# A change to a kernel

A Trainium2 kernel in Tile for eight cores. Each change is traced through the code before it is run; then its result is given, and at the end why.

## The inputs

From the reference program:

~~~python
D_MODEL = 1024
BATCH = 1
SEQ = 512
DEPTH = 2
DEC_BATCH = 1
DEC_SEQ = 256
PAST_LEN = 128
GRID_W = 64
HEAD_DIM = 64
D_FF = 2752
NORM_EPS = 1e-6
ROPE_THETA = 10000.0
Q_BLOCK = 128
NA_HEADS = 8
NA_WIN_ROWS = 8
NA_WIN_COLS = 16
MLA_HEADS = 8
MLA_Q_RANK = 384
MLA_KV_RANK = 256
MLA_NOPE_DIM = 64
MLA_ROPE_DIM = 32
MLA_V_DIM = 64
GQA_HEADS = 16
GQA_KV_HEADS = 4
N_EVEN = (DEPTH + 1) // 2
N_ODD = DEPTH // 2
NA_WIDTH = NA_HEADS * HEAD_DIM
AB_IN_WIDTH = 3 * NA_WIDTH + MLA_Q_RANK + MLA_KV_RANK + MLA_ROPE_DIM
AB_OUT_WIDTH = NA_WIDTH + MLA_HEADS * MLA_V_DIM
C_OUT_WIDTH = GQA_HEADS * HEAD_DIM
C_IN_WIDTH = C_OUT_WIDTH + 2 * GQA_KV_HEADS * HEAD_DIM
kernel_name = "hybrid_grid_encoder_na_mla_gqa"
_drawn_inputs = setup_float32
def setup_float32(seed: int = 0) -> dict:
    key = jax.random.key(0)
    ks = jax.random.split(key, 24)
    def dense(k, shape, fan_in):
        return jax.random.normal(k, shape, jnp.float32) * (fan_in ** -0.5)
    def gain(k, shape):
        return 1.0 + 0.02 * jax.random.normal(k, shape, jnp.float32)
    return {
        "x_prompt": jax.random.normal(ks[0], (BATCH, SEQ, D_MODEL), jnp.float32),
        "x_sample": jax.random.normal(ks[1], (DEC_BATCH, DEC_SEQ, D_MODEL), jnp.float32),
        "norm_ffn1": gain(ks[2], (DEPTH, D_MODEL)),
        "ffn1_wg": dense(ks[3], (DEPTH, D_MODEL, D_FF), D_MODEL),
        "ffn1_wu": dense(ks[4], (DEPTH, D_MODEL, D_FF), D_MODEL),
        "ffn1_wd": dense(ks[5], (DEPTH, D_FF, D_MODEL), D_FF),
        "norm_mix": gain(ks[6], (DEPTH, D_MODEL)),
        "ab_w_in": dense(ks[7], (N_EVEN, D_MODEL, AB_IN_WIDTH), D_MODEL),
        "ab_na_bias": 0.02 * jax.random.normal(ks[8], (N_EVEN, NA_HEADS, 2 * NA_WIN_ROWS - 1, 2 * NA_WIN_COLS - 1), jnp.float32),
        "ab_q_norm": gain(ks[9], (N_EVEN, MLA_Q_RANK)),
        "ab_w_uq": dense(ks[10], (N_EVEN, MLA_Q_RANK, MLA_HEADS * (MLA_NOPE_DIM + MLA_ROPE_DIM)), MLA_Q_RANK),
        "ab_kv_norm": gain(ks[11], (N_EVEN, MLA_KV_RANK)),
        "ab_w_ukv": dense(ks[12], (N_EVEN, MLA_KV_RANK, MLA_HEADS * (MLA_NOPE_DIM + MLA_V_DIM)), MLA_KV_RANK),
        "ab_w_out": dense(ks[13], (N_EVEN, AB_OUT_WIDTH, D_MODEL), AB_OUT_WIDTH),
        "c_w_in": dense(ks[14], (N_ODD, D_MODEL, C_IN_WIDTH), D_MODEL),
        "c_q_norm": gain(ks[15], (N_ODD, HEAD_DIM)),
        "c_k_norm": gain(ks[16], (N_ODD, HEAD_DIM)),
        "c_w_out": dense(ks[17], (N_ODD, C_OUT_WIDTH, D_MODEL), C_OUT_WIDTH),
        "norm_ffn2": gain(ks[18], (DEPTH, D_MODEL)),
        "ffn2_wg": dense(ks[19], (DEPTH, D_MODEL, D_FF), D_MODEL),
        "ffn2_wu": dense(ks[20], (DEPTH, D_MODEL, D_FF), D_MODEL),
        "ffn2_wd": dense(ks[21], (DEPTH, D_FF, D_MODEL), D_FF),
        "final_norm": gain(ks[22], (D_MODEL,)),
    }
def setup_float32(seed=0):
    import zlib
    import numpy as np
    out = dict(_drawn_inputs(seed))
    spreads = {}
    factors = {'norm_ffn1': 4.479,
     'norm_mix': 8.0,
     'ab_na_bias': 8.0,
     'ab_q_norm': 8.0,
     'ab_kv_norm': 8.0,
     'c_q_norm': 8.0,
     'c_k_norm': 8.0,
     'norm_ffn2': 5.111,
     'final_norm': 2.825}
    for name, (base, spread) in spreads.items():
        noise = np.random.default_rng([zlib.crc32(name.encode()), seed]).standard_normal(out[name].shape)
        drawn = base * np.exp(spread * noise) if base else spread * noise
        out[name] = __import__('jax').numpy.asarray(drawn.astype(out[name].dtype))
    for name, factor in factors.items():
        out[name] = (out[name] * factor).astype(out[name].dtype)
    return out
def setup_inputs():
    return {k: jnp.asarray(v).astype(jnp.bfloat16) for k, v in setup_float32(0).items()}
~~~

## The kernel

This version passes the check below. Parts that the changes do not touch are left out, as marked.

~~~python
import numpy as np
import ml_dtypes
import concourse.bass as bass
from concourse import mybir
BF = mybir.dt.bfloat16
F32 = mybir.dt.float32
HF = mybir.dt.float16
RF = mybir.dt.float32r
I32 = mybir.dt.int32
ALU = mybir.AluOpType
ACTF = mybir.ActivationFunctionType
AX = mybir.AxisListType
EPS = 1e-6
KT = 8
DFF = 344
FT = [(0, 128), (128, 128), (256, 88)]
ORD = (2, 0, 1)
# ... lines 18 to 85 left out
class Tasks:
    LAT = {"P": 0.12, "D": 0.14, "A": 0.2, "X": 0.7, "Z": 0.0}
    def __init__(self, slots):
        self.now = 0.0
        self.tasks = []
        self.ev = {}
        self.engine = {e: 0.0 for e in self.LAT}
        self.free = {t: [0.0] * n for t, n in slots.items()}
        self.n = 0
    def spawn(self, prio, gen):
        self.n += 1
        self.tasks.append([prio, self.n, gen, self.now, ("Z", 0.0)])
    def sig(self, name, lat=0.0):
        self.ev[name] = self.now + lat
    def rel(self, tag, lat=0.0):
        self.free[tag].append(self.now + lat)
# ... lines 102 to 113 left out
    def run(self):
        while self.tasks:
            best = None
            for t in self.tasks:
                st = self._start(t)
# ... lines 119 to 121 left out
            now, t = best[0][0], best[1]
# ... lines 123 to 126 left out
            elif w[0] == "alt":
                d, back = min((max(t[3], self.engine[e]) + d, e) for e, d in w[1:])
                self.engine[back] = d
                now = d + self.LAT[back]
            elif not (isinstance(w, tuple) and w[0] == "w"):
                for e, d in [w] if isinstance(w, tuple) else w:
                    if e == "Z":
                        now += d
                    else:
                        now = max(now, self.engine[e]) + d
# ... lines 137 to 142 stand in the diff
                self.tasks.remove(t)
def _na_mask():
    m = np.zeros((128, 2, 40), np.float32)
    for b in range(2):
        for j in range(32):
            col = 32 * b + j
            st = min(max(col - 8, 0), 48)
            for u in range(40):
                k = 24 * b + u
                if not (st <= k < st + 16):
                    m[j::32, b, u] = NEG
    return m
def kernel(tc, ins, outs):
# ... lines 156 to 169 left out
    tpad = nc.dram_tensor("na_pad", [32, 15, 144], BF)
    from contextlib import ExitStack
    ET = mybir.EngineType
    with ExitStack() as es:
        W = es.enter_context(tc.tile_pool(name="w", bufs=1))
        WK = es.enter_context(tc.tile_pool(name="wk", bufs=2))
# ... lines 176 to 182 stand in the diff
        nc.sync.dma_start(out=x_nat[64:96, :], in_=ins["x_sample"][0])
        ident = W.tile([128, 128], BF, name="ident")
        nc.sync.dma_start(out=ident[:], in_=t_ident[:])
        g1_nat = W.tile([16, 128], BF, name="g1_nat")
        nc.scalar.dma_start(out=g1_nat[:], in_=ins["norm_ffn1"].rearrange("l (k p) -> (l k) p", p=128))
        wg, wu, wd = {}, {}, {}
        def ffn_views(i, l):
            wt = W.tile([128, 2 * KT * DFF + 3072], BF, name=f"wt{i}{l}", tag="wt", bufs=3)
            key = (i, l)
            wg[key] = wt[:, 0:KT * DFF].rearrange("p (k f) -> p k f", k=KT)
            wu[key] = wt[:, KT * DFF:2 * KT * DFF].rearrange("p (k f) -> p k f", k=KT)
            v = wt[:, 2 * KT * DFF:].rearrange("p (t d) -> p t d", t=3)
            wd[key] = [v[:, t] for t in range(3)]
            return v
        def load_gu(i, l, nm, dst, gate=None):
# ... lines 198 to 205 left out
        wsg = WK.tile([128, KT, DFF], BF, name="wsg", tag="rv0", bufs=1)
        wsu = WK.tile([128, KT, DFF], BF, name="wsu", tag="rv1", bufs=1)
        wsd = WK.tile([128, 3, 1024], BF, name="wsd", tag="rv2", bufs=1)
# ... lines 209 to 213 left out
        wg[1, 0], wu[1, 0] = (t[:, 0:KT * DFF].rearrange("p (k f) -> p k f", k=KT) for t in wr)
        wd[1, 0] = [wr[0][:, KT * DFF:], wr[1][:, KT * DFF:], wr2[:]]
# ... lines 216 to 222 left out
        for i, nm in enumerate(("c_q_norm", "c_k_norm")):
# ... lines 224 to 228 left out
        ones = W.tile([128, 128], BF, name="ones")
# ... lines 230 to 245 left out
        g_bias = W.tile([128, 2, 12, 40], BF, name="g_bias")
# ... lines 247 to 252 left out
        v_ml = [W.tile([128, 4, 128], HF, name="v_mlp"), W.tile([128, 2, 128], HF, name="v_mls")]
        v_g = []
        kvw = [[W.tile([128, 8, 40], F32, name=f"kvw{b}", tag=f"kvw{b}") for b in range(2)],
               [W.tile([128, 4, 40], F32, name=f"kvws{b}", tag=f"kvws{b}") for b in range(2)]]
        k_ml = [W.tile([128, 512], F32, name="k_mlp", tag="kq0"), W.tile([128, 256], F32, name="k_mls", tag="kq1")]
        k_g = []
        nc.vector.memset(b_sb[:], 0.0)
        for t in v_na[0] + v_na[1]:
            nc.vector.memset(t[:, :, 64:128], 0.0)
        for t in v_ml:
# ... lines 263 to 269 stand in the diff
        xT = [xa[:, c] for c in range(3)]
# ... lines 271 to 294 stand in the diff
        def t_load_mix0():
            yield ("w", ("H", 0, ORD[2]))
            nc.vector.tensor_copy(out=w_c[0:1, 0, 0:1], in_=H[ORD[2]][0][0][0:1, 0, 0:1].bitcast(F32))
# ... lines 298 to 324 left out
            nc.scalar.copy(out=w_uqa[:, :, 96:128], in_=w_uq[:, :, 64:96])
            for o in (64, 96):
                nc.vector.tensor_scalar(out=w_uqb[:, :, o:o + 16], in0=w_uq[:, :, 80:96], scalar1=-1.0, scalar2=None, op0=ALU.mult)
                nc.scalar.copy(out=w_uqb[:, :, o + 16:o + 32], in_=w_uq[:, :, 64:80])
            sig("w0", 0.5)
            yield ("A", 1.4)
            nc.scalar.copy(out=w_na[:], in_=wsn[:])
            sig("wn")
            yield ("X", 5.5)
            yield ("D", 1.14)
            for b in range(2):
# ... lines 336 to 342 stand in the diff
            nc.tensor.transpose(gp2[:], g_nat[:], ident[0:63, 0:63])
            nc.vector.tensor_copy(out=gT[:], in_=gp2[:])
            rel("sm")
            nc.vector.tensor_scalar(out=gT[:, 56:59], in0=gT[:, 56:59], scalar1=float((384 / 1024) ** 0.5 * 96 ** -0.5), scalar2=None, op0=ALU.mult)
            nc.vector.tensor_scalar(out=gT[:, 59:61], in0=gT[:, 59:61], scalar1=float((256 / 1024) ** 0.5), scalar2=None, op0=ALU.mult)
            nc.vector.tensor_scalar(out=gT[:, 61:62], in0=gT[:, 61:62], scalar1=0.125, scalar2=None, op0=ALU.mult)
        def t_load_rest():
            def gate(st, c):
                g = gates[st, c]
                return g.bitcast(F32) if st == 1 else g
            yield ("w", ("H", 1, ORD[2]))
# ... lines 354 to 375 left out
            qz.append(W.tile([128, 2, 512], HF, name="qzp", tag="kq0"))
            qz.append(W.tile([128, 2, 256], HF, name="qzs", tag="kq1"))
            v_g.append(W.tile([128, 4, 2, 128], HF, name="v_gp", tag="vp"))
            v_g.append(W.tile([128, 2, 2, 128], HF, name="v_gs", tag="vs"))
            k_g.append(W.tile([128, 512], HF, name="k_gp", tag="kvw0"))
            k_g.append(W.tile([128, 256], HF, name="k_gs", tag="kvws0"))
# ... lines 382 to 431 left out
        gtab, qz, gates = [], [], {}
        H, C, oTs = [None] * 3, [None] * 3, {}
        def exchange(c, out, in_, rearrange=None, repeat=None, nm=""):
            print("VT", nm + str(c).strip("c"), T.now)
            with tc.collective(replica_groups=GROUPS, shared_outs=[out[:]], sems=1, stream=f"s{c}") as cc:
                inc = cc.remote_dma_broadcast_einops(out[:], in_[:], remote_sem=cc.sems[0], rearrange=rearrange, repeat=repeat)
                cc.wait_inc(cc.sems[0], inc, acquire=[out[:]])
        def rsqrt(y, x, sfx, steps=2):
            t = WK.tile(list(x.shape), F32, name="nt" + sfx, bufs=1)
            yield ("D", 0.1)
            nc.vector.tensor_scalar(out=y.bitcast(I32), in0=x.bitcast(I32), scalar1=-0.5, scalar2=float(0x5F3759DF), op0=ALU.mult, op1=ALU.add)
            for _ in range(steps):
                yield ("D", 0.1)
                nc.vector.tensor_tensor(out=t[:], in0=y, in1=y, op=ALU.mult)
                yield ("D", 0.1)
                nc.vector.scalar_tensor_tensor(out=t[:], in0=x, scalar=-0.5, in1=t[:], op0=ALU.mult, op1=ALU.mult)
                yield ("D", 0.1)
                nc.vector.scalar_tensor_tensor(out=y, in0=t[:], scalar=1.5, in1=y, op0=ALU.add, op1=ALU.mult)
        MM = 0.131
        def copy(eng, out, in_):
            if eng == "A":
                nc.scalar.copy(out=out, in_=in_)
            else:
                nc.vector.tensor_copy(out=out, in_=in_)
        def mm_k(out, w_of, Hk):
            n, m = len(Hk), len(Hk[0])
            for k in range(n):
                if k * m % 8 == 0:
                    yield ("P", min(8, (n - k) * m) * MM)
                for i in range(m):
                    nc.tensor.matmul(out, lhsT=w_of(k), rhs=Hk[k][i], start=(k == 0 and i == 0), stop=(k == n - 1 and i == m - 1))
        def r8(ap):
            return ap.rearrange("p (r j) -> p r j", r=8)
        def t_xg(st, x, done, c):
            yield ("acq", "xg")
            yield ("D", 0.34)
            xg = WK.tile([128, 8, 32], F32, name="xg", bufs=3)
            nc.vector.tensor_tensor(out=xg[:], in0=x, in1=G_NORM[st].unsqueeze(2).to_broadcast([128, 8, 32]), op=ALU.mult)
            done.append(xg)
            sig(("xg", st, c))
        def norm_steps(st, c):
            x = xT[c]
            yield ("A", 0.31)
            sq = WK.tile([128, 8, 32], BF, name=f"sq{c}", bufs=1)
            nc.scalar.activation(out=sq[:], in_=x, func=ACTF.Square)
            T.now -= 0.5
            done = []
            spawn(-100, t_xg(st, x, done, c))
            T.now += 0.5
            yield ("acq", "sm")
            yield ("P", 0.22)
            ss = PS.tile([128, 32], F32, name="ss", tag="sm")
            for k in range(KT):
                nc.tensor.matmul(ss[:], lhsT=ones[:], rhs=sq[:, k, :], start=(k == 0), stop=(k == KT - 1))
            yield ("D", 0.1)
            rs = WK.tile([128, 32], F32, name=f"rs{c}", bufs=1)
            xe = WK.tile([128, 32], F32, name=f"xe{c}", bufs=1)
            nc.vector.tensor_scalar(out=xe[:], in0=ss[:], scalar1=EPS, scalar2=None, op0=ALU.add)
            rel("sm")
            yield from rsqrt(rs[:], xe[:], f"n{c}")
            yield ("w", ("xg", st, c))
            xg = done[0]
            yield from gather_steps(st, c, xg, rs[:])
            rel("xg")
        def gather_steps(st, c, xg, rs):
            split = st < 2
            rb = rs.unsqueeze(1).to_broadcast([128, 8, 32])
            yield ("D", 0.34)
            dt = RF if split else HF
            h = WK.tile([128, 8, 32], dt, name=f"h{c}", tag=f"h{c}", bufs=1)
            nc.vector.tensor_tensor(out=h[:], in0=xg[:], in1=rb, op=ALU.mult)
            if st == 6:
                yield from finish(c, h)
                return
# ... lines 506 to 511 stand in the diff
            yield ("X", 2.92 if split else 1.46)
            if st >= 1:
                gates[st, c] = Hn[0:1, 0, 0, 0:1]
            sig(("H", st, c))
        def t_post(st, c, send, scale):
            dt = send.dtype
            yield ("Z", 0.35)
            recv = WK.tile([128, 8, 256], dt, name=f"rv{c}", tag=f"rv{c}", bufs=1)
            exchange(c, recv, send.rearrange("p r k j -> p r (k j)"), rearrange="R p S f -> S p R f", nm="rv")
            yield ("X", 1.46 if dt == HF else 2.92)
            x = xT[c].rearrange("p k j -> p (k j)")
            if dt == HF:
# ... lines 524 to 529 left out
                nc.vector.scalar_tensor_tensor(out=x, in0=acc[:], scalar=scale, in1=x, op0=ALU.mult, op1=ALU.add)
                rel("sm")
            else:
                yield ("D", 1.14)
                nc.vector.tensor_tensor(out=recv[:, 0:4, :], in0=recv[:, 0:4, :], in1=recv[:, 4:8, :], op=ALU.add)
                yield ("D", 0.6)
                nc.vector.tensor_tensor(out=recv[:, 0:2, :], in0=recv[:, 0:2, :], in1=recv[:, 2:4, :], op=ALU.add)
                yield ("D", 0.34)
                nc.vector.tensor_tensor(out=recv[:, 0, :], in0=recv[:, 0, :], in1=recv[:, 1, :], op=ALU.add)
                yield ("D", 0.34)
# ... lines 540 to 555 stand in the diff
            yield ("X", 1.46)
            if c < 2:
                dst = outs[0][0].rearrange("(r c p) d -> c p r d", r=8, c=2)[c]
            else:
                dst = outs[1][0].rearrange("(r p) d -> p r d", r=8)
# ... lines 561 to 569 stand in the diff
                        nc.tensor.matmul(ps[:, e, :], lhsT=w_of(t, dt), rhs=rhs_of(t), start=(t == 0), stop=(t == nk - 1))
                eng = yield ("alt", ("A", 0.48), ("D", 0.6))
# ... lines 572 to 578 stand in the diff
            nc.scalar.activation(out=th[0:fn, :], in_=ps[0:fn, 0, :], func=ACTF.Tanh, scale=0.5)
            yield ("D", 0.34)
            ga = WK.tile([128, 256], F32, name="ga", bufs=2)
# ... lines 582 to 588 stand in the diff
            yield ("w", ("H", st, c))
            yield ("acq", "fg")
# ... lines 591 to 598 stand in the diff
            rel("fg")
            yield ("w", ("act", id(act)))
            send = WK.tile([128, 8, 8, 32], F32 if st == 0 else HF, name=f"send{c}", tag=f"H{c}", bufs=1)
            yield from down(lambda t, dt: wd[key][t][0:FT[t][1], dt * 128:(dt + 1) * 128], lambda t: act[0:FT[t][1], t, :], 3, send)
            rel("act")
            T.ev.pop(("act", id(act)))
            spawn(-100, t_post(st, c, send, 0.25))
        def t_out_proj(st, c, w):
            for a in range(2):
                yield ("w", ("o", st, c, a))
            send = WK.tile([128, 8, 8, 32], HF, name=f"send{c}", tag=f"H{c}", bufs=1)
            yield from down(lambda t, dt: w[:, dt * 128:(dt + 1) * 128], lambda t: oTs[st, c][:], 1, send)
            spawn(-100, t_post(st, c, send, 1.0))
# ... lines 612 to 644 stand in the diff
            hl = WK.tile([128, 2, 8, 32], HF, name="hl", bufs=2)
            nc.scalar.copy(out=hl[:, 0], in_=h[:])
# ... lines 647 to 655 stand in the diff
                        nc.tensor.matmul(pl[:, m], lhsT=w_c[:, k, m * 128:(m + 1) * 128], rhs=hl[:, i, k, :], start=(k + i == 0), stop=(k + i == KT))
            yield ("A", 0.23)
            sq = WK.tile([128, 5, 32], F32, name="sqc", bufs=2)
            nc.scalar.activation(out=sq[:], in_=pl[:, 0:5, :], func=ACTF.Square)
            yield ("A", 0.12)
            cT = WK.tile([128, 11, 32], HF, name=f"cT{c}", bufs=1)
            nc.scalar.copy(out=cT[:, 5, :], in_=pl[:, 5, :])
# ... lines 663 to 669 stand in the diff
            for g, (a, b) in enumerate(((0, 3), (3, 5))):
                for m in range(a, b):
                    nc.tensor.matmul(ss[:, g, :], lhsT=ones_f[:], rhs=sq[:, m, :], start=(m == a), stop=(m == b - 1))
# ... lines 673 to 675 left out
            nc.vector.tensor_scalar(out=xe[:, 0, :], in0=ss[:, 0, :], scalar1=EPS * 384 / 1024, scalar2=None, op0=ALU.add)
            nc.vector.tensor_scalar(out=xe[:, 1, :], in0=ss[:, 1, :], scalar1=EPS * 256 / 1024, scalar2=None, op0=ALU.add)
            rel("sm")
            yield from rsqrt(rs[:], xe[:], f"c{c}")
# ... lines 680 to 691 left out
        q0 = {}
        def q0_tile(c):
            if c not in q0:
                if c < 2:
                    qa = WK.tile([128, 2, 256], F32, name="qna", tag="grs", bufs=1)
                    qb = WK.tile([128, 2, 256], F32, name="qml", tag="gxe", bufs=1)
                    q0[0], q0[1] = (qa[:, 0], qb[:, 0]), (qa[:, 1], qb[:, 1])
                    nc.vector.memset(qa[64:128], 0.0)
                else:
                    qa = WK.tile([128, 2, 256], F32, name="qs", tag="gk", bufs=1)
                    q0[2] = (qa[:, 0], qa[:, 1])
                    nc.vector.memset(qa[64:128, 0], 0.0)
            return q0[c]
        def t_na_proj(c):
# ... lines 706 to 713 stand in the diff
            if c < 2:
                cp = [(q[0:64], None), (kvw[0][c][:, :, 8 * c:8 * c + 32], kv),
                      (kvw[0][1][:, :, 0:8], kv[:, :, 24:32]) if c == 0 else (kvw[0][0][:, :, 32:40], kv[:, :, 0:8])]
            else:
                kv = ps[:, 1, :].rearrange("p (r u) -> p r u", r=4)
                cp = [(q[0:64].rearrange("p (b r j) -> p b r j", b=2, r=4), None)] + [(kvw[1][b][:], kv[:, :, 24 * b:24 * b + 40]) for b in range(2)]
            for o, i in cp:
                eng = yield ("alt", ("A", 0.28), ("D", 0.3))
                if i is not None:
                    copy(eng, o, i)
                    continue
                i = ps[0:64, 0, :] if c < 2 else ps[0:64, 0, :].rearrange("p (r b j) -> p b r j", b=2, r=4)
                if eng == "A":
# ... lines 727 to 756 stand in the diff
            t1 = WK.tile([128, 256], F32, name="mt1", tag="th", bufs=2)
# ... lines 758 to 817 stand in the diff
            for t in range(kt):
                nc.tensor.matmul(o[:], lhsT=v_na[s][b][:, t, :], rhs=PTn[0:80, t, :], start=(t == 0), stop=False)
            for t in range(nm // 128):
                nc.tensor.matmul(o[:], lhsT=v_ml[s][:, t, :], rhs=PTm[:, t, :], start=False, stop=(t == nm // 128 - 1))
            rel("PT")
            rel("PT")
            eng = yield ("alt", ("A", 0.2), ("D", 0.2))
            if s == 0:
# ... lines 826 to 833 stand in the diff
            s, o = (0, c * 256) if c < 2 else (1, 0)
            yield ("w", ("H", 4, c))
# ... lines 836 to 843 stand in the diff
            sq = WK.tile([128, 2, 256], BF, name="gsq", bufs=2)
            nc.scalar.activation(out=sq[:], in_=ps[:], func=ACTF.Square)
            yield ("D", 0.6)
            y2 = WK.tile([128, 2, 256], HF, name="gy2", bufs=2)
            nc.vector.tensor_tensor(out=y2[:], in0=ps[:], in1=stab[:, :, c, :], op=ALU.mult)
            yield ("D", 0.6)
            y1 = WK.tile([128, 2, 256], HF, name="gy1", bufs=2)
            nc.vector.tensor_tensor(out=y1[:], in0=ps[:], in1=ctab[:, :, c, :], op=ALU.mult)
# ... lines 852 to 858 stand in the diff
            ss = PS.tile([128, 2, 2, 2], F32, name="gss", tag="sm")
            for i in range(2):
                for a in range(2):
                    nc.tensor.matmul(ss[:, i, a, :], lhsT=sq[:, i, a * 128:a * 128 + 128], rhs=ind_m[:], start=True, stop=True)
            yield ("D", 0.1)
            rs = rsq[c] = WK.tile([128, 2, 2, 2], F32, name=f"gr{c}", bufs=1)
# ... lines 865 to 873 stand in the diff
                eng = yield ("alt", ("A", 0.27), ("D", 0.33))
                copy(eng, qz[s][64 * u:64 * u + 64, u, o:o + 256], rot[64 * u:64 * u + 64, 0, :])
            yield from rsqrt(rs[:], xe[:], f"g{c}")
            yield ("D", 0.4)
            dg = WK.tile([128, 2, 128], F32, name="gdg", bufs=2)
            for a in range(2):
                nc.vector.tensor_scalar(out=dg[:, a], in0=ident_f[:], scalar1=rs[:, 1, a, 0:1], scalar2=1024.0, op0=ALU.mult, op1=ALU.mult)
# ... lines 881 to 887 stand in the diff
            nc.tensor.matmul(bc[:], lhsT=ones_f[:], rhs=dg[:].rearrange("p a b -> p (a b)"), start=True, stop=True)
            for h in (0, 64):
                yield ("D", 0.34)
                nc.vector.tensor_tensor(out=k_g[s][h:h + 64, o:o + 256], in0=kr[:], in1=bc[0:64, :], op=ALU.mult)
            rel("sm")
            rel("gq")
# ... lines 894 to 956 stand in the diff
        for i, c in enumerate(ORD):
            for st, key in ((0, (1, 0)), (2, (2, 0)), (3, (1, 1)), (5, (2, 1))):
                spawn(st * 10 + i, t_ffn(st, c, key))
            spawn(10 + i, t_na_proj(c))
            spawn(10 + i, t_mla_proj(c))
            spawn(40 + i, t_gqa_proj(c))
            for a in range(2):
                spawn(13 + i, t_ab_attn(c, a))
                spawn(43 + i, t_gqa_attn(c, a))
            spawn(8 + i, t_out_proj(1, c, w_abo))
            spawn(38 + i, t_out_proj(4, c, w_co))
# ... lines 968 to 971 left out
~~~

## The check

Each version is built for the chip and then run in the instruction-level simulator with its race detector on. The run must end, and the outputs must be finite and agree with the reference within bounds. A version can fail by a data race, a semaphore race, a deadlock, NaN or inf, wrong values, a read of memory that it has not written, or a refusal by the build. The simulator fills memory that was never written with NaN and refuses most reads of bytes that still belong to an earlier tile. Tile gives a tile its slot at its first write; tiles of one tag take their slots in the order in which the code first writes them, while other ready work may be reordered; a deadlock over slots is found when the kernel is built.

## Change 1, to the kernel above

~~~diff
--- before.py
+++ after.py
@@ -137,6 +137,7 @@
                         self.engine[e] = now
                         now += self.LAT[e]
             self.now = t[3] = now
+            self.prio = t[0]
             try:
                 t[4] = t[2].send(back)
             except StopIteration:
@@ -176,7 +177,7 @@
         PS = es.enter_context(tc.tile_pool(name="ps", bufs=2, space=bass.MemoryType.PSUM))
         es.enter_context(tc.manual_schedule(engines={ET.PE, ET.Activation, ET.DVE, ET.SP}))
         pid = nc.sync.partition_id()
-        T = Tasks({"gu": 2, "dn": 2, "s": 2, "sm": 2, "act": 2, "xg": 3, "P": 3, "PT": 4, "att": 3, "gq": 2, "fg": 1})
+        T = Tasks({"b": 6, "sm": 2, "act": 2, "xg": 3, "P": 4, "PT": 6, "att": 4, "pair": 3, "gq": 2, "fg": 1})
         sig, rel, spawn = T.sig, T.rel, T.spawn
         x_nat = WK.tile([96, 1024], BF, name="x_nat", tag="H1", bufs=1)
         nc.sync.dma_start(out=x_nat[0:64, :], in_=ins["x_prompt"][0])
@@ -263,7 +264,7 @@
             nc.vector.memset(t[:, :, 0:64], 0.0)
         nc.vector.memset(w_uqb[:, :, 0:64], 0.0)
         nc.vector.memset(w_c[:, :, 640:704], 0.0)
-        xps = PS.tile([128, 8, 96], BF, name="xps", tag="gu")
+        xps = PS.tile([128, 8, 96], BF, name="xps", tag="b", bufs=6)
         for k in range(KT):
             nc.tensor.transpose(xps[:, k, :], x_nat[:, k * 128:(k + 1) * 128], ident[0:96, 0:96])
         xa = W.tile([128, 3, 8, 32], F32, name="xa")
@@ -271,24 +272,8 @@
         gps = PS.tile([128, 16], BF, name="gps", tag="sm")
         nc.tensor.transpose(gps[:], g1_nat[:], ident[0:16, 0:16])
         gT1 = W.tile([128, 16], F32, name="gT1")
-        nc.vector.tensor_copy(out=xa[:], in_=xps[:].rearrange("p k (c j) -> p c k j", c=3))
-        nc.vector.tensor_copy(out=gT1[:], in_=gps[:])
-        sqa = WK.tile([128, 8, 3, 32], BF, name="sqa", tag="th", bufs=2)
-        nc.scalar.activation(out=sqa[:].rearrange("p k c j -> p c k j"), in_=xa[:], func=ACTF.Square)
-        ssa = PS.tile([128, 96], F32, name="ssa", tag="sm")
-        for k in range(KT):
-            nc.tensor.matmul(ssa[:], lhsT=ones[:], rhs=sqa[:, k].rearrange("p c j -> p (c j)"), start=(k == 0), stop=(k == KT - 1))
-        rsa = W.tile([128, 96], F32, name="rsa")
-        xea = WK.tile([128, 96], F32, name="xea", tag="xe0", bufs=1)
-        nc.vector.tensor_scalar(out=xea[:], in0=ssa[:], scalar1=EPS, scalar2=None, op0=ALU.add)
-        nc.scalar.copy(out=wg[1, 0], in_=wsg[:])
-        nc.scalar.copy(out=wu[1, 0], in_=wsu[:])
-        for t, fn in enumerate((128, 128, 88)):
-            nc.scalar.copy(out=wd[1, 0][t][0:fn], in_=wsd[0:fn, t])
         ident_h = W.tile([128, 128], HF, name="ident_h")
-        nc.scalar.copy(out=ident_h[:], in_=ident[:])
         ident_f = W.tile([128, 128], F32, name="ident_f")
-        nc.scalar.copy(out=ident_f[:], in_=ident[:])
         gT = W.tile([128, 63], F32, name="gT")
         G_NORM = [gT1[:, 0:8], gT[:, 16:24], gT[:, 32:40], gT[:, 8:16], gT[:, 24:32], gT[:, 40:48], gT[:, 48:56]]
         w_ab = ins["ab_w_in"][0].rearrange("(k p) f -> p k f", p=128)
@@ -336,7 +321,7 @@
                 nc.vector.tensor_tensor(out=g_bias[:, b], in0=g_raw[:, b], in1=mask_t[:, b].unsqueeze(1).to_broadcast([128, 12, 40]), op=ALU.add)
             sig("bias")
         def t_gains():
-            yield ("Z", 14.0)
+            yield ("Z", 13.0)
             yield ("acq", "sm")
             yield [("P", 0.05), ("D", 0.4)]
             gp2 = PS.tile([128, 63], BF, name="gp2", tag="sm")
@@ -506,6 +491,15 @@
             if st == 1:
                 spawn(-50, t_mla_own(c, h))
             yield ("Z", 0.35)
+            if st == 0 and c == ORD[0]:
+                Hs = WK.tile([128, 2, 8, 4, 32], dt, name=f"H{c}", tag=f"H{c}", bufs=1)
+                for i in range(2):
+                    exchange(c if i == 0 else "x", Hs[:, i].rearrange("p r k j -> p r (k j)"), h[:, 4 * i:4 * i + 4].rearrange("p k j -> p (k j)"), repeat="R p f -> S p R f", nm="H")
+                H[c] = [[Hs[:, k // 4, :, k % 4, :]] for k in range(KT)]
+                yield ("X", 1.46)
+                sig(("H", st, c))
+                yield ("X", 1.46)
+                return
             Hn = WK.tile([128, 8, 8, 32], dt, name=f"H{c}", tag=f"H{c}", bufs=1)
             exchange(c, Hn.rearrange("p r k j -> p r (k j)"), h.rearrange("p k j -> p (k j)"), repeat="R p f -> S p R f", nm="H")
             H[c] = [[Hn[:, :, k, :]] for k in range(KT)]
@@ -540,16 +534,16 @@
                 nc.vector.scalar_tensor_tensor(out=x, in0=recv[:, 0, :], scalar=scale, in1=x, op0=ALU.mult, op1=ALU.add)
             yield from norm_steps(st + 1, c)
         def finish(c, h):
-            yield ("acq", "s")
+            yield ("acq", "b")
             yield ("P", 0.8)
-            pp = PS.tile([32, 8, 128], HF, name="py", tag="s")
+            pp = PS.tile([32, 8, 128], HF, name="py", tag="b", bufs=6)
             for k in range(KT):
                 nc.tensor.transpose(pp[:, k, :], h[:, k, :], ident_h[:])
             yield ("D", 0.6)
             yn = WK.tile([32, 1024], BF, name=f"yn{c}", tag=f"H{c}", bufs=1)
             nc.vector.tensor_copy(out=yn[:, 0:512].rearrange("p (k d) -> p k d", k=4), in_=pp[:, 0:4])
             nc.scalar.copy(out=yn[:, 512:1024].rearrange("p (k d) -> p k d", k=4), in_=pp[:, 4:8])
-            rel("s", 0.1)
+            rel("b", 0.1)
             yield ("Z", 0.35)
             Y = W.tile([32, 8, 1024], BF, name=f"Y{c}", tag="wt", bufs=3)
             exchange(c, Y, yn, repeat="R p f -> S p R f", nm="Y")
@@ -561,9 +555,9 @@
             nc.sync.dma_start(out=dst, in_=Y[:])
         def down(w_of, rhs_of, nk, send):
             for d2 in range(4):
-                yield ("acq", "dn")
+                yield ("acq", "b")
                 yield ("P", 2 * nk * MM)
-                ps = PS.tile([128, 2, 256], F32, name="dn", tag="dn")
+                ps = PS.tile([128, 2, 256], F32, name="dn", tag="b", bufs=6)
                 for e in range(2):
                     dt = d2 * 2 + e
                     for t in range(nk):
@@ -572,7 +566,7 @@
                 o = send[:, :, d2 * 2:d2 * 2 + 2, :].rearrange("p r d j -> p d r j")
                 i = ps[:].rearrange("p d (r j) -> p d r j", r=8)
                 copy(eng, o, i)
-                rel("dn")
+                rel("b")
         def t_act(ps, act, f, fn):
             yield ("A", 0.27)
             th = WK.tile([128, 256], F32, name="th", bufs=2)
@@ -582,7 +576,7 @@
             nc.vector.scalar_tensor_tensor(out=ga[0:fn, :], in0=th[0:fn, :], scalar=1.0, in1=ps[0:fn, 0, :], op0=ALU.add, op1=ALU.mult)
             yield ("D", 0.34)
             nc.vector.tensor_tensor(out=act[0:fn, f, :], in0=ps[0:fn, 1, :], in1=ga[0:fn, :], op=ALU.mult)
-            rel("gu")
+            rel("b")
             if f == 2:
                 sig(("act", id(act)))
         def t_ffn(st, c, key):
@@ -591,8 +585,8 @@
             yield ("acq", "act")
             act = WK.tile([128, 3, 256], RF if st == 0 else HF, name="act", bufs=2)
             for f, (f0, fn) in enumerate(FT):
-                yield ("acq", "gu")
-                ps = PS.tile([128, 2, 256], F32, name="gu", tag="gu")
+                yield ("acq", "b")
+                ps = PS.tile([128, 2, 256], F32, name="gu", tag="b", bufs=6)
                 for g, w in ((0, wg[key]), (1, wu[key])):
                     yield from mm_k(ps[0:fn, g, :], lambda k: w[:, k, f0:f0 + fn], H[c])
                 spawn(-10, t_act(ps, act, f, fn))
@@ -612,33 +606,33 @@
         def softmax_steps(S, nk, kt, kn, sc=None):
             w = nk / 512
             yield ("D", 0.1 + 0.5 * w)
-            nm = WK.tile([128, 1], F32, name="nm", bufs=4)
+            nm = WK.tile([128, 1], F32, name="nm", bufs=6)
             nc.vector.reduce_max(out=nm[:], in_=S, axis=AX.X, negate=True)
             if sc is not None:
                 yield ("D", 0.07)
                 nc.vector.tensor_scalar(out=nm[:], in0=nm[:], scalar1=sc, scalar2=None, op0=ALU.mult)
             yield ("acq", "P")
             yield ("A", 0.1 + 0.4 * w)
-            P = WK.tile([128, 512], HF, name="P", bufs=3)
-            l = WK.tile([128, 1], F32, name="l", bufs=4)
+            P = WK.tile([128, 512], HF, name="P", bufs=4)
+            l = WK.tile([128, 1], F32, name="l", bufs=6)
             nc.scalar.activation(out=P[:, 0:nk], in_=S, func=ACTF.Exp, bias=nm[:], scale=1.0 if sc is None else sc, accum_out=l[:])
-            rel("gu")
+            rel("b")
             yield ("D", 0.08)
-            rl = WK.tile([128, 1], F32, name="rl", bufs=4)
+            rl = WK.tile([128, 1], F32, name="rl", bufs=6)
             nc.vector.reciprocal(out=rl[:], in_=l[:])
             yield ("D", 0.08 + 0.2 * w)
             nc.vector.tensor_scalar(out=P[:, 0:nk], in0=P[:, 0:nk], scalar1=rl[:], scalar2=None, op0=ALU.mult)
-            yield ("acq", "s")
+            yield ("acq", "b")
             yield ("P", 0.09 * kt)
-            pp = PS.tile([128, 4, 128], HF, name="pp", tag="s")
+            pp = PS.tile([128, 4, 128], HF, name="pp", tag="b", bufs=6)
             for t in range(kt):
                 nc.tensor.transpose(pp[0:kn, t, :], P[:, t * kn:(t + 1) * kn], ident_h[:])
             rel("P")
             yield ("acq", "PT")
             eng = yield ("alt", ("A", 0.1 + 0.1 * kt), ("D", 0.07 + 0.14 * kt))
-            PT = WK.tile([128, 4, 128], HF, name="PT", bufs=4)
+            PT = WK.tile([128, 4, 128], HF, name="PT", bufs=6)
             copy(eng, PT[0:kn, 0:kt, :], pp[0:kn, 0:kt, :])
-            rel("s")
+            rel("b")
             return PT
         def t_mla_own(c, h):
             yield ("A", 0.31)
@@ -647,9 +641,9 @@
             yield ("D", 0.34)
             nc.vector.tensor_tensor(out=hl[:, 1], in0=h[:], in1=hl[:, 0], op=ALU.subtract)
             yield ("w", "w0")
-            yield ("acq", "gu")
+            yield ("acq", "b")
             yield ("P", 2.54)
-            pl = PS.tile([128, 6, 32], F32, name="pc", tag="gu")
+            pl = PS.tile([128, 6, 32], F32, name="pc", tag="b", bufs=6)
             for m in range(6):
                 for k in range(KT):
                     for i in range(2):
@@ -663,7 +657,7 @@
             yield ("D", 0.23)
             cg = WK.tile([128, 5, 32], F32, name="cg", bufs=2)
             nc.vector.tensor_tensor(out=cg[:], in0=pl[:, 0:5, :], in1=gT[:, 56:61].unsqueeze(2).to_broadcast([128, 5, 32]), op=ALU.mult)
-            rel("gu")
+            rel("b")
             yield ("acq", "sm")
             yield ("P", 0.4)
             ss = PS.tile([128, 2, 32], F32, name="ssc", tag="sm")
@@ -706,8 +700,8 @@
             yield ("w", ("H", 1, c))
             yield ("w", "wn")
             q = q0_tile(c)[0]
-            yield ("acq", "gu")
-            ps = PS.tile([128, 2, 256], F32, name="qkv", tag="gu")
+            yield ("acq", "b")
+            ps = PS.tile([128, 2, 256], F32, name="qkv", tag="b", bufs=6)
             for g, w in ((1, w_na[:, :, 64:192]), (0, w_na[:, :, 0:128])):
                 yield from mm_k(ps[:, g, :], lambda k: w[:, k, :], H[c])
             kv = r8(ps[:, 1, :])
@@ -727,30 +721,30 @@
                     nc.scalar.activation(out=o, in_=i, func=ACTF.Copy, scale=0.125)
                 else:
                     nc.vector.tensor_scalar(out=o, in0=i, scalar1=0.125, scalar2=None, op0=ALU.mult)
-            rel("gu")
+            rel("b")
             sig(("na", c))
         def t_na_v(s):
             for c in ((0, 1), (2,))[s]:
                 yield ("w", ("na", c))
             n = 4 if s == 0 else 2
             for b in range(2):
-                yield ("acq", "s")
+                yield ("acq", "b")
                 yield ("P", n * 0.13)
-                pp = PS.tile([128, 4, 128], F32, name="ppv", tag="s")
+                pp = PS.tile([128, 4, 128], F32, name="ppv", tag="b", bufs=6)
                 kv = kvw[s][b].rearrange("p r u -> p (r u)")
                 for t in range(n):
                     nc.tensor.transpose(pp[0:80, t, :], kv[:, 80 * t:80 * t + 80], ident_f[:])
                 eng = yield ("alt", ("A", 0.33), ("D", 0.35))
                 copy(eng, v_na[s][b][:, :, 0:64], pp[0:80, 0:n, 64:128])
-                rel("s")
+                rel("b")
             sig(("nav", s))
         def t_mla_proj(c):
             s, o = (0, c * 256) if c < 2 else (1, 0)
             yield ("w", ("C", c))
             yield ("w", "wn")
             q = q0_tile(c)[1]
-            yield ("acq", "gu")
-            ps = PS.tile([128, 2, 256], F32, name="mq", tag="gu")
+            yield ("acq", "b")
+            ps = PS.tile([128, 2, 256], F32, name="mq", tag="b", bufs=6)
             for g, w in ((0, w_uqa), (1, w_uqb)):
                 yield from mm_k(ps[:, g, :], lambda k: w[:, k, :], [[C[c][:, :, k, :], C[c][:, :, 6 + k, :]] for k in range(3)])
             yield ("D", 0.68)
@@ -758,60 +752,79 @@
             t2 = WK.tile([128, 256], F32, name="mt2", tag="ga", bufs=2)
             nc.vector.tensor_tensor(out=t1[:], in0=ps[:, 0, :], in1=mcq_t[:, c, :], op=ALU.mult)
             nc.vector.tensor_tensor(out=t2[:], in0=ps[:, 1, :], in1=msq_t[:, c, :], op=ALU.mult)
-            rel("gu")
+            rel("b")
             yield ("D", 0.34)
             if c < 2:
                 nc.vector.tensor_tensor(out=q, in0=t1[:], in1=t2[:], op=ALU.add)
             else:
                 v = lambda a: a[:].rearrange("p (r b j) -> p b r j", b=2, r=4)
                 nc.vector.tensor_tensor(out=q.rearrange("p (b r j) -> p b r j", b=2, r=4), in0=v(t1), in1=v(t2), op=ALU.add)
-            yield ("acq", "gu")
-            pk = PS.tile([128, 256], F32, name="mk", tag="gu")
+            yield ("acq", "b")
+            pk = PS.tile([128, 256], F32, name="mk", tag="b", bufs=6)
             yield from mm_k(pk[:], lambda k: w_ukv[:, k, :], [[C[c][:, :, 3 + k, :], C[c][:, :, 9 + k, :]] for k in range(2)])
             yield ("A", 0.5)
             kv = WK.tile([128, 256], HF, name="mkv", bufs=1)
             nc.scalar.copy(out=kv[:], in_=pk[:])
             nc.scalar.copy(out=k_ml[s][0:64, o:o + 256], in_=pk[0:64, :])
-            rel("gu")
+            rel("b")
             yield ("D", 0.34)
             nc.vector.tensor_tensor(out=r8(k_ml[s][64:128, o:o + 256]), in0=C[c][64:128, :, 5, :], in1=r8(mck_t[64:128, c, :]), op=ALU.mult)
-            yield ("acq", "s")
+            yield ("acq", "b")
             yield ("P", 0.15)
-            pv = PS.tile([128, 2, 128], HF, name="pvm", tag="s")
+            pv = PS.tile([128, 2, 128], HF, name="pvm", tag="b", bufs=6)
             for a in range(2):
                 nc.tensor.transpose(pv[:, a, :], kv[:, a * 128:a * 128 + 128], ident_h[:])
             yield ("D", 0.2)
             t0 = o // 128
             nc.vector.tensor_copy(out=v_ml[s][:, t0:t0 + 2, 64:128], in_=pv[:, :, 64:128])
-            rel("s")
+            rel("b")
             sig(("ml", c))
+        def t_na_head(c, a, PTs):
+            s = 0 if c < 2 else 1
+            b = c if s == 0 else a
+            nr = 8 if s == 0 else 4
+            nk = nr * 40
+            m0 = (4 - 4 * a) if s == 0 else 4
+            yield ("acq", "att")
+            yield ("acq", "b")
+            yield ("P", 0.82 * nk / 320)
+            S = PS.tile([128, 512], F32, name="Sna", tag="b", bufs=6)
+            nc.tensor.matmul(S[:, 0:nk], lhsT=ident[:], rhs=g_bias[:, b, m0:m0 + nr, :].rearrange("p m u -> p (m u)"), start=True, stop=False)
+            nc.tensor.matmul(S[:, 0:nk], lhsT=q0[c][0][:, a * 128:a * 128 + 128], rhs=kvw[s][b].rearrange("p r u -> p (r u)"), start=False, stop=True)
+            PTs[0] = yield from softmax_steps(S[:, 0:nk], nk, nr // 2, 80)
+            rel("att")
+            sig(("pt", 1, c, a, 0))
+        def t_mla_head(c, a, PTs):
+            s = 0 if c < 2 else 1
+            nm = 512 if s == 0 else 256
+            yield ("acq", "att")
+            yield ("acq", "b")
+            yield ("P", 1.05 * nm / 512)
+            S = PS.tile([128, 512], F32, name="Sml", tag="b", bufs=6)
+            nc.tensor.matmul(S[:, 0:nm], lhsT=q0[c][1][:, a * 128:a * 128 + 128], rhs=k_ml[s][:], start=True, stop=True)
+            PTs[1] = yield from softmax_steps(S[:, 0:nm], nm, nm // 128, 128)
+            rel("att")
+            sig(("pt", 1, c, a, 1))
         def t_ab_attn(c, a):
             s = 0 if c < 2 else 1
             yield ("w", ("nav", s))
             yield ("w", "bias")
             for cc in ((0, 1), (2,))[s]:
                 yield ("w", ("ml", cc))
-            yield ("acq", "att")
             if a == 0:
                 oTs[1, c] = WK.tile([128, 256], HF, name=f"oT{c}", tag=f"oT{c}", bufs=1)
-            oT, (qn, qm) = oTs[1, c], q0[c]
+            oT = oTs[1, c]
             b = c if s == 0 else a
             nr = 8 if s == 0 else 4
-            nk = nr * 40
             kt = nr // 2
-            m0 = (4 - 4 * a) if s == 0 else 4
-            yield ("acq", "gu")
-            yield ("P", 0.82 * nk / 320)
-            S = PS.tile([128, 512], F32, name="Sna", tag="gu")
-            nc.tensor.matmul(S[:, 0:nk], lhsT=ident[:], rhs=g_bias[:, b, m0:m0 + nr, :].rearrange("p m u -> p (m u)"), start=True, stop=False)
-            nc.tensor.matmul(S[:, 0:nk], lhsT=qn[:, a * 128:a * 128 + 128], rhs=kvw[s][b].rearrange("p r u -> p (r u)"), start=False, stop=True)
-            PTn = yield from softmax_steps(S[:, 0:nk], nk, kt, 80)
             nm = 512 if s == 0 else 256
-            yield ("acq", "gu")
-            yield ("P", 1.05 * nm / 512)
-            S2 = PS.tile([128, 512], F32, name="Sml", tag="gu")
-            nc.tensor.matmul(S2[:, 0:nm], lhsT=qm[:, a * 128:a * 128 + 128], rhs=k_ml[s][:], start=True, stop=True)
-            PTm = yield from softmax_steps(S2[:, 0:nm], nm, nm // 128, 128)
+            yield ("acq", "pair")
+            PTs = [None, None]
+            spawn(T.prio, t_na_head(c, a, PTs))
+            spawn(T.prio, t_mla_head(c, a, PTs))
+            for u in range(2):
+                yield ("w", ("pt", 1, c, a, u))
+            PTn, PTm = PTs
             yield ("acq", "sm")
             yield ("P", 0.066 * (kt + nm // 128))
             o = PS.tile([128, 128], F32, name="o", tag="sm")
@@ -826,8 +839,8 @@
                 copy(eng, oT[:, a * 128:a * 128 + 128], o[:])
             else:
                 copy(eng, oT[:].rearrange("p (r b j) -> p b r j", r=4, b=2)[:, a], o[:].rearrange("p (r j) -> p r j", r=4))
+            rel("pair")
             rel("sm")
-            rel("att")
             sig(("o", 1, c, a))
         rsq = {}
         def t_gqa_proj(c):
@@ -836,8 +849,8 @@
             yield ("w", "qz")
             yield ("acq", "gq")
             ctab, stab = gtab[0][:, 0], gtab[0][:, 1]
-            yield ("acq", "gu")
-            ps = PS.tile([128, 2, 256], F32, name="gp", tag="gu")
+            yield ("acq", "b")
+            ps = PS.tile([128, 2, 256], F32, name="gp", tag="b", bufs=6)
             for i in (1, 0):
                 yield from mm_k(ps[:, i, :], lambda k: w_g[0][:, k, 128 * i:128 * i + 128], H[c])
             yield ("A", 0.48)
@@ -852,7 +865,7 @@
             yield ("A", 0.27)
             xb = WK.tile([128, 256], HF, name="gxb", bufs=2)
             nc.scalar.copy(out=xb[:], in_=ps[:, 1, :])
-            rel("gu")
+            rel("b")
             spawn(-20, t_gqa_v(c, xb))
             yield ("acq", "sm")
             yield ("P", 0.3)
@@ -865,9 +878,9 @@
             xe = WK.tile([128, 2, 2, 2], F32, name="gx", bufs=2)
             nc.vector.tensor_scalar(out=xe[:], in0=ss[:], scalar1=EPS, scalar2=None, op0=ALU.add)
             rel("sm")
-            yield ("acq", "dn")
+            yield ("acq", "b")
             yield ("P", 0.53)
-            rot = PS.tile([128, 2, 256], F32, name="grot", tag="dn")
+            rot = PS.tile([128, 2, 256], F32, name="grot", tag="b", bufs=6)
             nc.tensor.matmul(rot[:].rearrange("p a b -> p (a b)"), lhsT=ident_h[:], rhs=y1[:].rearrange("p a b -> p (a b)"), start=True, stop=False)
             nc.tensor.matmul(rot[:].rearrange("p a b -> p (a b)"), lhsT=swap_m[:], rhs=y2[:].rearrange("p a b -> p (a b)"), start=False, stop=True)
             for u in range(2):
@@ -881,7 +894,7 @@
             yield ("A", 0.27)
             kr = WK.tile([64, 256], F32, name="gkr", bufs=2)
             nc.scalar.copy(out=kr[:], in_=rot[0:64, 1, :])
-            rel("dn")
+            rel("b")
             yield ("acq", "sm")
             yield ("P", 0.55)
             bc = PS.tile([128, 256], F32, name="gbc", tag="sm")
@@ -894,63 +907,83 @@
             sig(("gk", c))
         def t_gqa_v(c, xb):
             s, o = (0, c * 256) if c < 2 else (1, 0)
-            yield ("acq", "s")
+            yield ("acq", "b")
             yield ("P", 0.15)
-            pv = PS.tile([128, 2, 128], HF, name="pvg", tag="s")
+            pv = PS.tile([128, 2, 128], HF, name="pvg", tag="b", bufs=6)
             for a in range(2):
                 nc.tensor.transpose(pv[:, a, :], xb[:, a * 128:a * 128 + 128], ident_h[:])
             yield ("A", 0.4)
             t0 = o // 128
             for u in range(2):
                 nc.scalar.copy(out=v_g[s][:, t0:t0 + 2, u, 64 * u:64 * u + 64], in_=pv[:, :, 64:128])
-            rel("s")
+            rel("b")
             sig(("gv", c))
+        def t_gqa_head(c, a, u, PTs):
+            s, o = (0, c * 256) if c < 2 else (1, 0)
+            nk = 512 if s == 0 else 256
+            yield ("acq", "att")
+            yield ("acq", "b")
+            yield ("P", 0.26 * nk / 512)
+            S = PS.tile([128, 512], F32, name="Sg", tag="b", bufs=6)
+            nc.tensor.matmul(S[:, 0:nk], lhsT=qz[s][:, u, o + a * 128:o + a * 128 + 128], rhs=k_g[s][:], start=True, stop=True)
+            PTs[u] = yield from softmax_steps(S[:, 0:nk], nk, nk // 128, 128, sc=rsq[c][:, 0, a, u:u + 1])
+            rel("att")
+            sig(("pt", 4, c, a, u))
         def t_gqa_attn(c, a):
-            s, o = (0, c * 256) if c < 2 else (1, 0)
+            s = 0 if c < 2 else 1
             for cc in ((0, 1), (2,))[s]:
                 yield ("w", ("gk", cc))
                 yield ("w", ("gv", cc))
-            yield ("acq", "att")
             if a == 0:
                 oTs[4, c] = WK.tile([128, 256], HF, name=f"oT{c}", tag=f"oT{c}", bufs=1)
             oT = oTs[4, c]
-            nk = 512 if s == 0 else 256
-            PTs = []
+            n = (512 if s == 0 else 256) // 128
+            yield ("acq", "pair")
+            PTs = [None, None]
             for u in range(2):
-                yield ("acq", "gu")
-                yield ("P", 0.26 * nk / 512)
-                S = PS.tile([128, 512], F32, name="Sg", tag="gu")
-                nc.tensor.matmul(S[:, 0:nk], lhsT=qz[s][:, u, o + a * 128:o + a * 128 + 128], rhs=k_g[s][:], start=True, stop=True)
-                PT = yield from softmax_steps(S[:, 0:nk], nk, nk // 128, 128, sc=rsq[c][:, 0, a, u:u + 1])
-                PTs.append(PT)
+                spawn(T.prio, t_gqa_head(c, a, u, PTs))
+            for u in range(2):
+                yield ("w", ("pt", 4, c, a, u))
             yield ("acq", "sm")
-            yield ("P", 0.132 * (nk // 128))
+            yield ("P", 0.132 * n)
             ops = PS.tile([128, 128], F32, name="o", tag="sm")
-            n = nk // 128
             for u in range(2):
                 for t in range(n):
                     nc.tensor.matmul(ops[:], lhsT=v_g[s][:, t, u, :], rhs=PTs[u][:, t, :], start=(u == 0 and t == 0), stop=(u == 1 and t == n - 1))
             rel("PT")
             rel("PT")
+            rel("pair")
             eng = yield ("alt", ("A", 0.2), ("D", 0.2))
             copy(eng, oT[:, a * 128:a * 128 + 128], ops[:])
             rel("sm")
-            rel("att")
             sig(("o", 4, c, a))
-        for _ in rsqrt(rsa[:], xea[:], "a"):
-            pass
-        def t_norm0(c):
-            yield ("acq", "xg")
-            yield ("D", 0.34)
-            xg = WK.tile([128, 8, 32], F32, name="xg", bufs=3)
-            nc.vector.tensor_tensor(out=xg[:], in0=xT[c], in1=G_NORM[0].unsqueeze(2).to_broadcast([128, 8, 32]), op=ALU.mult)
-            yield from gather_steps(0, c, xg, rsa[:, 32 * c:32 * c + 32])
-            rel("xg")
-        T.now = 9.2
-        for c in ORD:
-            spawn(-100, t_norm0(c))
-        T.now = 10.0
-        T.engine = {e: 10.0 for e in T.engine}
+        def t_start(c):
+            yield ("D", 0.33)
+            nc.vector.tensor_copy(out=xT[c], in_=xps[:, :, 32 * c:32 * c + 32])
+            if c == ORD[0]:
+                spawn(-90, t_gain1())
+            yield from norm_steps(0, c)
+        def t_gain1():
+            yield ("D", 0.08)
+            nc.vector.tensor_copy(out=gT1[:], in_=gps[:])
+        def t_widen():
+            yield ("Z", 0.8)
+            yield ("A", 2.4)
+            nc.scalar.copy(out=wg[1, 0], in_=wsg[:])
+            yield ("A", 2.4)
+            nc.scalar.copy(out=wu[1, 0], in_=wsu[:])
+            for t, fn in enumerate((128, 128, 88)):
+                yield ("A", 0.95)
+                nc.scalar.copy(out=wd[1, 0][t][0:fn], in_=wsd[0:fn, t])
+            yield ("A", 0.2)
+            nc.scalar.copy(out=ident_h[:], in_=ident[:])
+            yield ("A", 0.2)
+            nc.scalar.copy(out=ident_f[:], in_=ident[:])
+        T.now = 4.95
+        T.engine = {e: 4.95 for e in T.engine}
+        for i, c in enumerate(ORD):
+            spawn(-100 + i, t_start(c))
+        spawn(-50, t_widen())
         spawn(-200, t_gains())
         spawn(-200, t_load_mix0())
         spawn(-200, t_load_rest())
~~~

### Trace

1. The hunks, in order.
- `self.prio = t[0]` records the running task's priority.
- Slot counts: `gu`, `dn`, `s` become `"b": 6`; P 4, PT 6, att 4, new `pair` 3.
- `xps` moves to tag `b`.
- The eager start block goes: copies to `xa` and `gT1`, joint norm, widening of `wsg`/`wsu`/`wsd`, `ident_h`, `ident_f`.
- `t_gains` waits 13.0.
- `gather_steps` splits the first H exchange into `Hs[:, 0]` and `Hs[:, 1]`, the second on stream `sx`.
- `finish`, `down`, `t_act`, `t_ffn`, the projections and the V transposes take tag `b`.
- `softmax_steps`: nm/l/rl bufs 6, P bufs 4, PT bufs 6.
- Attention is split into head tasks that fill `PTs`.
- `t_norm0` is replaced by `t_start`, `t_gain1`, `t_widen`; the modelled clock starts at 4.95.

2. PSUM space. Tags `b` (6) and `sm` (2) take 6 + 2 = 8 banks, the 8 banks of 2 KiB that the Trainium skill's PSUM page gives. The largest `b` tiles, such as [128,2,256] F32 and [32,8,128] HF, are 2048 bytes; `xps` is 8*96*2 = 1536. Each fits one bank, so no space is missing.

3. Can the merged `b` slots starve? A head takes `att` (4), then a `b` for S, then P. With 4 P slots and at most 4 heads in flight, P is always obtainable, and `rel("b")` follows the Exp. A second `b` for `pp` is taken only after that. PT: 3 pairs times 2 heads = 6 = its slots. `t_ffn` tiles are freed by `t_act`, which acquires nothing. `t_gqa_proj` releases `ps` before asking for `rot`; `t_mla_proj` likewise releases before `pk` and `pv`. No hold-and-wait cycle remains.

4. `xps` takes a real slot uncounted in `Tasks`. Its readers are the three `tensor_copy` lines in `t_start`, issued within the first microseconds, while the first `b` acquire in `t_ffn` waits for `("H", st, c)`. Closed.

5. Head tasks. `spawn(T.prio, ...)` runs in the same resume in which `self.prio = t[0]` was set. `PTs[0]`/`PTs[1]` are filled before `sig(("pt", ...))`, and the parent unpacks after both waits. The second product still uses `q0[c][1]`. `oTs` is set by the a = 0 task before its `pair` acquire; a = 1 has the same waits and priority and is spawned later. Values agree with the removed code.

6. The split exchange. `Hs` is [128,2,8,4,32], 2048 RF elements, as `Hn` was. For k = 0, 3, 7 the view is `Hs[:, 0, :, 0]`, `Hs[:, 0, :, 3]`, `Hs[:, 1, :, 3]`; sources are `h[:, 0:4]` and `h[:, 4:8]`. Each view is [128,8,32], so `mm_k` and `t_load_mix0` still index it correctly. Each collective has its own `cc.sems[0]` and acquires its own half. No shared increment appears.

7. Widened weights. `t_widen` gets its first A slot at about 6, then `wu` at about 8.5 and `wd` from about 11. The first H needs square, sum, seven rsqrt steps at 0.24 each, product and exchange: about 11. `wg` and `wu` are issued before it, and `down` comes several microseconds later. `ident_h` and `ident_f` precede their mixing-stage uses. Closed.

8. `gT1`. The writer is now `nc.vector.tensor_copy(out=gT1[:], in_=gps[:])` in `t_gain1`, spawned at -90. The first reader is `t_xg`, through `G_NORM[0] = gT1[:, 0:8]`, spawned at -100. No `yield ("w", ...)` joins them. Which is issued first?

9. Hand run, all engines at 4.95. `t_start(2)` takes D to 5.28, resumes at 5.28 + 0.14 = 5.42, issues its copy, spawns `t_gain1` at 5.42 and asks for A. `t_start(0)` can start D at 5.28 and takes it to 5.61. `t_start(2)` then takes A from 5.42 to 5.73 and resumes at 5.93, issuing `sq`. `T.now -= 0.5` makes 5.43, and `spawn(-100, t_xg(...))` enters `t_xg` there. Its `xg` acquire is free, since three slots exist.

10. At this point three tasks want D, whose clock is 5.61: `t_xg` for c = 2 (ready 5.43, priority -100), `t_start(1)` (-98) and `t_gain1` (ready 5.42, -90). All can start at exactly 5.61. The visible `now, t = best[0][0], best[1]` makes the start time the first key. The next key and `_start` are in omitted lines; the priorities -200 for loads, -100 for norms and stage numbers upward for later work indicate that lower goes first on a tie. On that reading `t_xg` resumes first and issues the product with `gT1` before any write to `gT1` has been issued.

11. Could Tile repair that order? It tracks accesses as they are traced, so a read traced before the only write has no producer; the later copy becomes a write after the read. DVE order also keeps the product first. The removed eager line `nc.vector.tensor_copy(out=gT1[:], in_=gps[:])` was what covered this read. If selection compared only ready times, 5.42 against 5.43, the copy would come first by 0.01; this is the one reading under which the access is covered.

12. `gps` also holds one `sm` slot uncounted. The `ss` tile of c = 2 fits the other; a second `ss` can take the slot that the `xe` of c = 2 frees, which is on DVE and does not wait on that second `ss`. No cycle results.

13. Weighing. Slots, banks, exchange and heads close. The remaining fault is the unordered `gT1`: the scheduling arithmetic puts its first read ahead of its write on the D tie at 5.61. The forecast is a read of never-written memory at the first `t_xg`, with the unseen selection key as the uncertainty.

Verdict before the run: it reads memory that it has not written, or goes out of bounds (chance of passing: 36 in 100).

### Result

The version read memory that it had not written, or went out of bounds.

~~~text
concourse.bass_interp.WorkerFailure: Worker process crashed during simulation: 3 (exit code 1), 4 (exit code 1), 5 (exit code 1), 6 (exit code 1), 7 (exit code 1), 8 (exit code 1)
Worker 3 raised RuntimeError: Attempt to read data for sbuf tensor gT1_181 (id: 40) accessed memory that's uninitialized
(The other workers' errors are in this exception's `raised`, and on stderr.)
~~~

## Trying a fix

Steps 8 to 11 found it: worker 3's `gT1_181` (id 40) is the `gT1` that `t_xg` reads through `G_NORM[0]` before `t_gain1` writes it. The copy must be issued before any task; issuing it during setup holds whatever the left-out selection key is.

~~~diff
--- before.py
+++ after.py
@@ -961,10 +961,6 @@
             yield ("D", 0.33)
             nc.vector.tensor_copy(out=xT[c], in_=xps[:, :, 32 * c:32 * c + 32])
-            if c == ORD[0]:
-                spawn(-90, t_gain1())
             yield from norm_steps(0, c)
-        def t_gain1():
-            yield ("D", 0.08)
-            nc.vector.tensor_copy(out=gT1[:], in_=gps[:])
+        nc.vector.tensor_copy(out=gT1[:], in_=gps[:])
         def t_widen():
             yield ("Z", 0.8)
~~~

The copy now precedes all three `t_xg` reads, and the last read of `gps` precedes every `ss`, so its uncounted `sm` slot returns. No tile or task wait is added. What remains is a fault hidden behind the first: the split exchange on stream `sx`, the pooled `b` slots or the shifted order of `t_widen` and `t_gains`. The trace found these sound, so a pass is likelier than not. Chance of passing: 77 in 100.

The patched version passed the check.

The pass confirms that the early write of `gT1` closes the fault; the patched version was not run on a chip. It cures it, but gives up the x copies' lead on DVE: all three now queue behind the `gT1` copy and what it waits for. "The copy must be issued before any task" is too strong: it need only precede the first `t_xg` read. "The trace found these sound" is false for `t_gains`, whose shifted order no step examined.

## Why change 1 failed

Tile builds dependencies in the order in which accesses are traced: a read traced before the only write gets no producer, and the later copy is ordered behind it. Before the change, the eager `nc.vector.tensor_copy(out=gT1[:], in_=gps[:])` stood ahead of every task and protected the read. A chip would be harmed too: the product would multiply by whatever bytes SBUF held, giving a wrong first normalisation (not run).

The trace in hindsight. The forecast was right. Steps 8 to 10 decided it, by finding no wait between `t_gain1` and `t_xg` and tying both at 5.61.

Step 6 is false where it says "`mm_k` and `t_load_mix0` still index it correctly": `t_load_mix0` reads `H[ORD[2]]`, chunk 1, which keeps the unsplit `Hn`; only chunk `ORD[0]`, 2, is split.

Step 11 is false where it calls a choice by ready times "the one reading under which the access is covered": `t_gain1` was spawned before `t_xg`, so a tie at 5.61 broken by the spawn number `self.n` would also have put the copy first. Step 10 rested on the left-out selection key. The failing run shows that the read came first, and the patched version, whose copy precedes every task, does not depend on that key. No second fault showed in its run.

To carry over. When an eager write is moved into a spawned task in a scheduler that fixes trace order by modelled time and priority, check that the write is issued before each first read whatever order the scheduler picks. A wait on a signal sent after the write does this, and so does issuing the write earlier in the reader's own task, before the reader is spawned, or ahead of all tasks. Spawn order alone does not.
